# A change to a kernel

A Trainium2 kernel in raw Bass. Each change is traced through the code before it is run; then its result is given, and at the end why.

## The inputs

From the reference program:

~~~python
D_MODEL = 1024
BATCH = 1
SEQ = 512
DEPTH = 2
DEC_BATCH = 1
DEC_SEQ = 32
PAST_LEN = 256
CHUNK = 64
N_META = 16
A_HEADS = 8
A_NOPE = 64
A_ROPE = 32
A_V = 64
A_LORA = 256
ROPE_THETA = 10000.0
B_QHEADS = 8
B_KVHEADS = 2
B_G = B_QHEADS // B_KVHEADS
B_HD = 64
B_WINDOW = 128
B_WCHUNKS = B_WINDOW // CHUNK
C_HEADS = 4
C_DK = 128
C_DV = 256
C_LOWRANK = 16
C_TAU = 16.0
C_BLOCK = 16
D_FF = 4 * D_MODEL
N_BRANCH = 3
Q_BLOCK = 128
EPS = 1e-6
NEG = -1e30
SPLITS = (A_HEADS * A_NOPE, A_HEADS * A_ROPE, A_LORA, A_ROPE,
          B_QHEADS * B_HD, B_KVHEADS * B_HD, B_KVHEADS * B_HD,
          C_HEADS * C_DK, C_HEADS * C_DK, C_HEADS * C_DV, C_LOWRANK, C_HEADS * C_DV,
          N_BRANCH * D_MODEL)
D_IN = sum(SPLITS)
kernel_name = 'hybrid_mla_swa_gla_stream_step'
_drawn_inputs = setup_inputs
def setup_inputs(seed: int = 0) -> dict:
    key = jax.random.key(seed)
    ks = iter(jax.random.split(key, 32))
    def nrm(shape, scale=1.0):
        return scale * jax.random.normal(next(ks), shape, jnp.float32)
    def gain(shape):
        return 1.0 + 0.05 * jax.random.normal(next(ks), shape, jnp.float32)
    win = min(B_WINDOW, PAST_LEN)
    return {
        'x_prompt': nrm((BATCH, SEQ, D_MODEL)),
        'x_sample': nrm((DEC_BATCH, DEC_SEQ, D_MODEL)),
        'cache_A_ckv': nrm((DEPTH, DEC_BATCH, PAST_LEN, A_LORA)),
        'cache_A_krope': nrm((DEPTH, DEC_BATCH, PAST_LEN, A_ROPE)),
        'cache_A_meta_ckv': nrm((DEPTH, DEC_BATCH, N_META, A_LORA)),
        'cache_A_meta_krope': nrm((DEPTH, DEC_BATCH, N_META, A_ROPE)),
        'cache_B_k': nrm((DEPTH, DEC_BATCH, win, B_KVHEADS, B_HD)),
        'cache_B_v': nrm((DEPTH, DEC_BATCH, win, B_KVHEADS, B_HD)),
        'cache_B_meta_k': nrm((DEPTH, DEC_BATCH, N_META, B_KVHEADS, B_HD)),
        'cache_B_meta_v': nrm((DEPTH, DEC_BATCH, N_META, B_KVHEADS, B_HD)),
        'state_C': nrm((DEPTH, DEC_BATCH, C_HEADS, C_DK, C_DV), 0.5),
        'meta_tokens': nrm((N_META, D_MODEL)),
        'g_pre_mix': gain((DEPTH, D_MODEL)),
        'w_in': nrm((DEPTH, D_MODEL, D_IN), D_MODEL ** -0.5),
        'g_kv': gain((DEPTH, A_LORA)),
        'w_uk': nrm((DEPTH, A_LORA, A_HEADS, A_NOPE), A_LORA ** -0.5),
        'w_uv': nrm((DEPTH, A_LORA, A_HEADS, A_V), A_LORA ** -0.5),
        'b_sinks': nrm((DEPTH, B_QHEADS), 0.5),
        'w_alpha': nrm((DEPTH, C_LOWRANK, C_HEADS * C_DK), C_LOWRANK ** -0.5),
        'b_alpha': nrm((DEPTH, C_HEADS * C_DK), 0.1),
        'g_gla': gain((DEPTH, C_DV)),
        'w_up_a': nrm((DEPTH, A_HEADS * A_V, D_MODEL), (A_HEADS * A_V) ** -0.5),
        'w_up_b': nrm((DEPTH, B_QHEADS * B_HD, D_MODEL), (B_QHEADS * B_HD) ** -0.5),
        'w_up_c': nrm((DEPTH, C_HEADS * C_DV, D_MODEL), (C_HEADS * C_DV) ** -0.5),
        'w_out': nrm((DEPTH, D_MODEL, D_MODEL), D_MODEL ** -0.5),
        'g_post_mix': gain((DEPTH, D_MODEL)),
        'g_pre_mlp': gain((DEPTH, D_MODEL)),
        'w_ff1': nrm((DEPTH, D_MODEL, D_FF), D_MODEL ** -0.5),
        'w_ff2': nrm((DEPTH, D_FF, D_MODEL), D_FF ** -0.5),
        'g_post_mlp': gain((DEPTH, D_MODEL)),
    }
def setup_inputs(seed=0):
    import zlib
    import numpy as np
    out = dict(_drawn_inputs(seed))
    spreads = {}
    factors = {'b_sinks': 8.0}
    for name, (base, spread) in spreads.items():
        noise = np.random.default_rng([zlib.crc32(name.encode()), seed]).standard_normal(out[name].shape)
        drawn = base * np.exp(spread * noise) if base else spread * noise
        out[name] = jnp.asarray(drawn.astype(out[name].dtype))
    for name, factor in factors.items():
        out[name] = (out[name] * factor).astype(out[name].dtype)
    return out
~~~

## The kernel

This version passes the check below. Parts that the changes do not touch are left out, as marked.

~~~python
import concourse.bass as bass
from concourse import mybir
from contextlib import ExitStack
import numpy as np
F32 = mybir.dt.float32
F32R = mybir.dt.float32r
ALU = mybir.AluOpType
ACT = mybir.ActivationFunctionType
AX = mybir.AxisListType
P = 128
D = 1024
KD = D // P
SEQ, META, DEC = 512, 16, 32
T = SEQ + META + DEC
# ... lines 15 to 17 left out
PAST = 256
LORA, KL = 256, 2
# ... lines 20 to 23 left out
C_HEADS, C_DK, C_DV, C_LR = 4, 128, 256, 16
# ... lines 25 to 29 left out
META0, SAMP0 = SEQ, SEQ + META
MIXED = META + DEC
CKEYS = PAST + META
# ... lines 33 to 72 left out
NCONST = _at
# ... lines 74 to 84 left out
        self.count = {e: 0 for e in ("pe", "act", "dve", "pool")}
        self.known = known
        self.seen = {}
        self.layer = -1
    def done(self, engine, name=None):
        self.count[engine] += 1
        if name is not None:
            key = engine, self.layer, name
            assert key not in self.seen, key
            self.seen[key] = self.count[engine]
        return 1
    def mark(self, engine, name):
        self.seen[engine, self.layer, name] = self.count[engine]
    def at(self, engine, name, layer):
        if self.known is None:
            return 1
        return self.known[engine, layer, name]
def build(nc, io, known):
    st = Steps(known)
    ctx = ExitStack()
    with ctx:
# ... lines 106 to 109 left out
        def at(name, shape, dt, offset):
            size = 4 * int(np.prod(shape[1:]))
            assert offset + size <= 229344, (name, offset + size)
            return nc.alloc_sbuf_tensor_at(name, shape, dt, offset=offset)
# ... lines 114 to 117 left out
        row = 4 * T
# ... lines 119 to 121 left out
        r_x = region(8 * row)
# ... lines 123 to 127 left out
        work = place["next"]
# ... lines 129 to 148 left out
        const = at("const", [P, NCONST], F32, r_const)
        par = at("par", [P, DEPTH * NPARAM], F32, r_par)
        g_pre_mix = at("g_pre_mix", [P, DEPTH * KD], F32, r_gpre)
        def c_(name, rows=P):
            a, w = CONST[name]
            return const[0:rows, a:a + w]
# ... lines 155 to 183 left out
        gsq = at("gsq", [P, 2, T], F32, r_x)
        oh = at("oh", [P, 2, T], F32, r_x + 2 * row)
        vtok = at("vtok", [P, 6, 256], F32, r_x + 4 * row)
        qe = at("qe", [P, T], F32, r_x + 4 * row + 6144)
        gsig = sig
        cksq = at("cksq", [P, 2, T], F32, r_oc + 14 * row)
        ckv_off = 229344 - 2 * row
        assert wk["next"] <= ckv_off
        ckv = at("ckv", [P, KL, T], F32, ckv_off)
        tail_rows = at("tail_rows", [P, BLK + 1], F32, ckv_off - 96)
        q_cat = at("q_cat", [P, A_HEADS, T], F32, keep)
        oa_raw = at("oa_raw", [P, 4, 2, T], F32, keep)[:, :, 0, :]
        oa_lo = at("oa_lo", [P, 4, 2, T], F32R, keep)[:, :, 0, :]
        oa_hi = at("oa_hi", [P, 4, 2, T], F32R, keep)[:, :, 1, :]
        wk["next"] = keep + 8 * row
        k_cat, k_off = wt("k_cat", [P, A_HEADS, KCOLS])
# ... lines 200 to 208 stand in the diff
        wuk = at("wuk", [P, KL, 512], F32, p_off)
        wuv = at("wuv", [P, KL, 512], F32, p_off + 4096)
        ptf_off = wk["next"]
# ... lines 212 to 220 stand in the diff
        assert a_end <= ckv_off and p_off + 8192 + row + 4 * KCOLS <= ckv_off, a_end
        wk["next"] = keep + 8 * row
        ob_raw, ob_lo, ob_hi = split_set("ob", 4, wk["next"])
        wk["next"] += 8 * row
        qb = at("qb", [P, 4, T], F32, wk["next"])
        wk["next"] += 4 * row
        kb = at("kb", [P, T], F32, ckv_off)
        vb = at("vb", [P, T], F32, ckv_off + row)
# ... lines 229 to 239 left out
        ps = ctx.enter_context(nc.psum_tensor("att", [P, 6, 512], F32))
        S0, S1, M_, T0, T1, O_ = range(6)
        PAIRS = [slice(0, 2), slice(3, 5)]
        pe_done, act_done, dve_done, pool_done = (sem(n) for n in ("pe_done", "act_done", "dve_done", "pool_done"))
# ... lines 244 to 247 left out
        a_loaded = {n: sem(f"a_{n}_loaded") for n in ("w_uk", "a_ckv", "w_uv", "a_kr")}
        b_loaded = sem("b_cache_loaded")
        k_spread = sem("rope_keys_spread")
        mask_loaded = sem("mixed_mask_loaded")
# ... lines 252 to 256 left out
        last_stored, latent_stored = sem("last_stored"), sem("latent_stored")
        rtmp = at("rtmp", [P, T], F32, p_off + 8192)
        DENSE_BANKS = [dps[0][:, 0:HALF], dps[1][:, 0:HALF]] + [ps[:, b, 0:HALF] for b in (T0, T1, M_, O_)]
        TWO, THREE, SIX = range(2), (0, 1, 4), range(6)
        FOUR = (0, 1, 4, 5)
        OWN, PREV = (S0, T0), (S1, T1)
        eps = c_("eps")
        STATE_IN = [0, 1, 2, 3, 4, 6]
        STATE_OUT = [1, 2, 3, 4, 5, 7]
        VTOK_PAIRS = [(1, 2), (3, 4), (5,)]
        VTOK_BANKS = [M_, O_, T1]
        VA_TILES = [
# ... lines 269 to 275 stand in the diff
        PAIR = ((64, 32), (16, 8), (4, 2))
        PAIR_BANK = (S0, S1, T0)
        def level_of(m):
            a, n = LEVEL_AT[m]
            return level[:, a:a + n]
        def level_mask(m, rows, width):
            a = CONST["selrep"][0] + 64 * LEVELS.index(m)
            return const[0:rows, a:a + width].bitcast(mybir.dt.int32)
# ... lines 284 to 302 left out
        def program(block):
            H = (slice(0, HALF), slice(HALF, T))
            def A(e, n, layer=None):
                return st.at(e, n, st.layer if layer is None else layer)
# ... lines 307 to 623 left out
            TWO_MIXED = 64 + MIXED
# ... lines 625 to 651 left out
            def prob_view(j, i):
                nk = key_count("a", i)
                c0 = 2 * key_count("a", 0) if i == 4 else 0
# ... lines 655 to 663 left out
            def prob_mixed(j):
                c0 = 2 * key_count("a", 0)
# ... lines 666 to 670 left out
            def _(sp):
                xs = io["x"].rearrange("(k p) t -> p k t", p=P)
                def load_x(hf):
                    for g in range(2):
                        sp.dma_start(x[:, 4 * g:4 * g + 4, H[hf]], xs[:, 4 * g:4 * g + 4, H[hf]]).then_inc(x_loaded[2 * hf + g], 16)
                def load(l, u):
                    slot = slot_of[l, u]
                    sp.dma_start(wraw[slot][:, :], io["w"][l * NU + u]).then_inc(w_loaded[slot], 16)
                def spread_keys(l, first):
                    if first == 0:
                        sp.wait_ge(dve_done, A("dve", "rope k", l))
                        sp.wait_ge(a_loaded["a_kr"], 32 * (l + 1))
                    else:
                        sp.wait_ge(dve_done, A("dve", "qrot 1", l))
                        sp.wait_ge(act_done, A("act", "qraw 1", l))
                    for h in range(first, first + 4):
                        sp.dma_start(k_cat[64:128, h, :], k_rope[64:128, :]).then_inc(k_spread, 16)
                sp.dma_start(const[:, 0:CONST_FIRST], io["const"][:, 0:CONST_FIRST]).then_inc(ones_loaded, 16)
# ... lines 689 to 697 left out
                for to, of, w in ((CONST_FIRST, CONST_FIRST, d0 - CONST_FIRST), (d0 + META, d0, dw - META),
                                  (d0, d0 + dw - META, META), (d0 + dw, d0 + dw, CONST_LOADED - d0 - dw)):
                    sp.dma_start(const[:, to:to + w], io["const"][:, of:of + w]).then_inc(rest_loaded, 16)
                sp.dma_start(par[:, :].rearrange("p (a n) -> p a n", a=DEPTH), io["par"].rearrange("a p n -> p a n")).then_inc(par_loaded, 16)
                sp.wait_ge(rest_loaded, 64)
                sp.dma_start(w_alpha[96:112, :], io["w_alpha"][0]).then_inc(par_loaded, 16)
                for l, u in list(slot_of)[LAP:]:
                    if slot_before[l, u] is not None:
                        pl, pu = slot_before[l, u]
                        sp.wait_ge(pe_done, A("pe", f"dense {pu}", pl))
                    if (l, u) in guard_of:
                        gl, gu = guard_of[l, u]
                        sp.wait_ge(pe_done, A("pe", f"dense {gu}", gl))
                    load(l, u)
                    if UNITS[u] == ("cv", 4):
                        sp.wait_ge(dve_done, A("dve", "c 1", l))
                        sp.dma_start(io["c_out"][bass.ds(l, 1)].rearrange("a (k p) n -> p (a k) n", p=P), ckv[:, :, :]).then_inc(latent_stored, 16)
                    if UNITS[u] in (("gate_c", 0), ("up_c", 0)):
                        spread_keys(l, 0 if UNITS[u][0] == "gate_c" else 4)
                    if UNITS[u] == ("gate_c", 1):
# ... lines 718 to 735 stand in the diff
                    for g in range(2):
                        sp.wait_ge(dve_done, A("dve", f"x post_mlp {4 * g + 3} {hf}", DEPTH - 1))
                        sp.dma_start(ys[:, 4 * g:4 * g + 4, H[hf]], x[:, 4 * g:4 * g + 4, H[hf]]).then_inc(last_stored, 16)
                sp.wait_ge(last_stored, 64)
                sp.wait_ge(latent_stored, 32 * DEPTH)
            @block.tensor
            def _(pe):
# ... lines 743 to 752 left out
                def dense_unit(u, hfs):
# ... lines 754 to 763 left out
                    if kind == "qn" and n == 2:
                        pe.wait_ge(act_done, A("act", f"gla rstd {C_HEADS - 1}"))
# ... lines 766 to 839 left out
                def gla(h, s):
# ... lines 841 to 852 left out
                    if s == "p lev 0":
# ... lines 854 to 858 left out
                        for i, pair in enumerate(PAIR):
                            pe.wait_ge(dve_done, A("dve", f"gla lev {h} {i}"))
                            for n_, m in ((1, pair[1]), (0, pair[0])):
                                e = level_of(m)
                                rows = 64 if m == 64 else P
                                for sb in range(4):
                                    c0 = 256 * n_ + 64 * sb
# ... lines 866 to 947 left out
                def prep_a(s):
                    if s in ("square", "load", "load cache"):
                        return
                    if s == 0:
                        pe.wait_ge(act_done, A("act", "ckv sq"))
# ... lines 953 to 956 left out
                        mm.then_inc(pe_done, st.done("pe", "prep a 0"))
# ... lines 958 to 960 left out
                    if at_step >= 2:
                        e = prep_evac(PREP_A[at_step - 2])
                        pe.wait_ge(by_name[e], A(e, f"prep a {PREP_A[at_step - 2]}"))
                    elif s == 1:
                        pe.wait_ge(act_done, A("act", f"gla rstd {C_HEADS - 1}"))
                    else:
                        pe.wait_ge(act_done, A("act", f"gla oevac {C_HEADS - 1}"))
# ... lines 968 to 971 left out
                    elif s in (2, 3):
                        u = UIDX["qr", s - 2]
                        pe.wait_ge(dve_done, A("dve", f"evac {u} 0 1"))
                        for hf in range(2):
                            mm = pe.matmul(ps[:, pair + hf, 0:HALF], c_("perm"), qr[:, s - 2, H[hf]],
                                           start=True, stop=True)
                    elif s in (4, 5, 6, 7):
                        if s == 4:
                            pe.wait_ge(dve_done, A("dve", "c 1"))
                            pe.wait_ge(a_loaded["w_uk"], 16 * (l + 1))
                        for hf, (c0, n) in enumerate(((0, 256), (256, T - 256))):
                            for k in range(KL):
                                mm = pe.matmul(ps[:, pair + hf, 0:n], wuk[:, k, 128 * (s - 4):128 * (s - 4) + 128],
                                               ckv[:, k, c0:c0 + n], start=(k == 0), stop=(k == KL - 1))
                    elif s in (8, 9):
                        pe.wait_ge(a_loaded["a_ckv"], 16 * (l + 1))
                        for i in range(2):
                            n = 2 * (s - 8) + i
                            for k in range(KL):
                                mm = pe.matmul(ps[:, pair + i, 0:CKEYS], wuk[:, k, 128 * n:128 * n + 128],
# ... lines 992 to 997 stand in the diff
                                               start=(k == 0), stop=(k == KL - 1))
                    mm.then_inc(pe_done, st.done("pe", f"prep a {s}"))
                def scores(br, j):
                    _, t, i = JOBS[br][j]
                    if br == "a":
                        if j >= 1:
                            pe.wait_ge(dve_done, A("dve", f"a shift {j - 1}"))
                        if j == 0:
# ... lines 1006 to 1010 left out
                            for e, name in PREP_A_OVER:
                                pe.wait_ge({"act": act_done, "dve": dve_done, "pool": pool_done}[e], A(e, name))
                        for a in range(2):
# ... lines 1014 to 1017 left out
                            else:
                                pe.wait_ge(dve_done, A("dve", f"a mixed {j - 3}"))
# ... lines 1020 to 1029 left out
                def turn(br, j):
                    _, t, i = JOBS[br][j]
                    pe.wait_ge(pool_done, A("pool", f"{br} prob {j}"))
                    if j >= 1:
                        pe.wait_ge(dve_done, A("dve", f"{br} turned {j - 1}"))
                    if j >= 2 and j % 2:
                        pe.wait_ge(dve_done, A("dve", f"{br} o {j - 2}"))
                    pb = prob_view(j, i)
                    if br == "a":
                        for a in range(2):
                            for kt in range(i + 1):
                                c0 = a * META + 128 * kt
                                pe.transpose(ps[:, T0 + a, 128 * kt:128 * kt + 128], pb[:, a, c0:c0 + 128], c_("ident"))
                            if a == 1:
                                nk = key_count(br, i)
# ... lines 1045 to 1057 stand in the diff
                    second = slice(128, 256)
                    tiles = [(va[:, 0, :], lambda a: ptf[:, a, 0:256], both)]
                    if i == 1:
                        tiles += [(va[:, 1, :], lambda a: ptf[:, a, 384:512], second)]
                    else:
                        tiles += [(va[:, 1, :], lambda a: ptf[:, a, 256:512], both),
                                  (va[:, 2, :], lambda a: pt_third[:, a, :], both),
                                  (va[:, 3, :], lambda a: pt_last[:, a, :], second)]
                    if j == 1:
                        pe.wait_ge(meta_spread, 32 * (l + 1))
                    tiles += [(va_meta.rearrange("p t a n -> p (t a n)"), lambda a: ptm, both)]
                    dst = ps[:, O_, 0:256]
# ... lines 1070 to 1079 stand in the diff
                            mm = pe.matmul(dst[64 * a:64 * a + 64, cols], v[:, hc], pt(a),
                                           start=(n_ == 0), stop=(n_ == len(tiles) - 1), skip_group_check=True)
                    mm.then_inc(pe_done, st.done("pe", f"a values {j}"))
                def prep_b(s):
                    if s == 0:
                        pe.wait_ge(act_done, A("act", f"evac {UIDX['vb', 0]} 0 1"))
                        pe.wait_ge(dve_done, A("dve", f"a o {len(jobs) - 1}"))
                        for i in range(4):
                            pe.transpose(ps[:, T0, 128 * i:128 * i + 128], vb[:, 128 * i:128 * i + 128], c_("ident"))
                        pe.wait_ge(act_done, A("act", "b keys"))
                        for i in range(3):
                            pe.transpose(ps[0:META + CHUNK, T1, 128 * i:128 * i + 128], vb_keys[:, i, :], c_("ident"))
                        mm = pe.transpose(ps[0:MIXED, T1, 384:512], vb[:, META0:T], c_("ident"))
                        mm.then_inc(pe_done, st.done("pe", "b vtok"))
                def b_scores(i):
                    if i > 0:
                        pe.wait_ge(dve_done, A("dve", f"b turned {i - 1} 1"))
# ... lines 1097 to 1101 left out
                    for g in range(B_G):
                        qc = slice(128 * i, 128 * i + 128) if i < 4 else slice(META0, T)
                        rows = P if i < 4 else MIXED
                        for n_ in range(2):
                            for t in range(2):
                                r64 = slice(64 * t, 64 * t + 64)
                                if i < 4:
                                    first = max(128 * i - CHUNK, 0)
                                    o, key = ((0, kb[r64, META0:SAMP0]), (META, kb[r64, first:128 * i + 128]))[n_]
                                    c0 = 208 * (g % 2) + o
                                else:
                                    o, key = ((0, kb_c[r64, :]), (WIN + META, kb[r64, META0:T]))[n_]
                                    c0 = 192 * (g % 2) + o
# ... lines 1115 to 1117 left out
                def b_turn(i, t):
                    pe.wait_ge(pool_done, A("pool", f"b prob {i} {t}"))
                    pb = prob_b(i, t)
# ... lines 1121 to 1183 left out
            def _(act):
# ... lines 1185 to 1189 left out
                count = {"stored": 0}
# ... lines 1191 to 1197 left out
                def link(ins, name=None):
                    ins.then_inc(act_done, st.done("act", name))
                    act.wait_ge(act_done, st.count["act"])
# ... lines 1201 to 1391 left out
                def prep_a(s):
# ... lines 1393 to 1443 left out
                def att(br, j):
                    n = len(JOBS[br])
                    if j < n:
                        _, t, i = JOBS[br][j]
                        k, sc = 2, A_SCALE
                        for tile in tiles_of(br, i):
# ... lines 1450 to 1454 left out
                            pb = prob_view(j, tile)
                            w = pb.shape[2]
                            rows, s0 = P, 8
# ... lines 1458 to 1464 left out
                def b(i, what):
                    if what == "scores":
                        nk = key_count("b", i)
                        for t in range(2):
                            act.wait_ge(dve_done, A("dve", f"b max {i} {t}"))
                            pb = prob_b(i, t)
# ... lines 1471 to 1477 left out
                for l, step in order:
# ... lines 1479 to 1501 left out
                    elif step[0] == "prep_b":
                        if step[1] == 0:
                            act.wait_ge(pe_done, A("pe", f"a values {len(jobs) - 1}"))
                            act.wait_ge(act_done, A("act", f"evac {UIDX['vb', 0]} 0 1"))
                            meta = vb[:, META0:SAMP0].rearrange("p (a n) -> p a n", a=1).to_broadcast([P, 3, META])
# ... lines 1507 to 1538 left out
            def _(dve):
                def link(ins, name=None):
                    ins.then_inc(dve_done, st.done("dve", name))
                    dve.wait_ge(dve_done, st.count["dve"])
# ... lines 1543 to 1565 left out
                def evac(u, outs, hfs):
# ... lines 1567 to 1572 left out
                    for o in (range(outs_of(kind)[0]) if outs is None else outs):
                        for hf in hfs:
# ... lines 1575 to 1577 left out
                            if kind.startswith("gate"):
                                dve.wait_ge(act_done, A("act", f"gate ln {u} {hf}"))
                                s = sig[:, n % 2, c]
                                ins = dve.scalar_tensor_tensor(s, src, 0.0, s, ALU.min, ALU.subtract)
# ... lines 1582 to 1601 left out
                                    ins = dve.tensor_copy({"ckv": ckv, "qr": qr}[kind][:, n, c], src)
# ... lines 1603 to 1611 left out
                            elif kind == "up_c":
# ... lines 1613 to 1615 left out
                                ins = dve.tensor_tensor(y[:, n, c], sig[:, n % 2, c], src, ALU.mult)
                            elif kind in ("up_a", "up_b"):
                                dve.wait_ge(act_done, A("act", f"sig {UIDX['gate_' + kind[-1], n + o]} {hf}"))
                                ins = dve.tensor_tensor(sig[:, o, c], sig[:, o, c], src, ALU.mult)
                            elif kind == "ff2":
# ... lines 1621 to 1625 left out
                                else:
                                    if hf == 0:
                                        dve.wait_ge(dve_done, A("dve", f"evac {UIDX['ff2', n - 8]} 0 1"))
                                    ins = dve.tensor_tensor(facc[:, m, c], facc[:, m, c], src, ALU.add)
# ... lines 1630 to 1702 left out
                def gla(h, s):
# ... lines 1704 to 1713 left out
                    if s.startswith("v lev"):
# ... lines 1715 to 1719 left out
                        for m in PAIR[i]:
                            for (e0, e1), (t0, t1) in spans_of(m):
# ... lines 1722 to 1725 left out
                                ins = dve.tensor_tensor(e_late, e_late, q_late, ALU.mult)
# ... lines 1727 to 1819 left out
                def prep_a(s):
# ... lines 1821 to 1845 left out
                    if s >= 4 and prep_evac(s) == "dve":
# ... lines 1847 to 1858 left out
                        elif s < 10:
                            for a, r in ((0, slice(0, 64)), (1, slice(64, 128))):
                                h = 4 * (s - 8) + a
                                dve.tensor_copy(k_cat[0:64, h:h + 3:2, 0:CKEYS], ps[r, pair, 0:CKEYS]
                                                ).then_inc(dve_done, st.done("dve", f"prep a {s}" if a == 1 else None))
                        else:
                            for i, (_, _, n, dst) in enumerate(VA_TILES[s - 10]):
                                dve.tensor_copy(dst, ps[0:n, pair.start + i, :]).then_inc(dve_done, st.done("dve", f"prep a {s}" if i == len(VA_TILES[s - 10]) - 1 else None))
                def att(br, j, up):
                    n = len(JOBS[br])
                    if j < n:
                        _, t, i = JOBS[br][j]
                        pb = prob_view(j, i)
                        nk = key_count(br, i)
                        rows = P if i < 4 else MIXED
                        sm = stat[0:rows, j % 2, :]
                        dve.wait_ge(pe_done, A("pe", f"{br} scores {j}"))
                        if j >= 2:
                            dve.wait_ge(pe_done, A("pe", f"{br} turn {j - 2}"))
                            dve.wait_ge(pool_done, A("pool", f"{br} prob {j - 2}"))
                        if br == "a" and i < 4:
                            nf = 128 * (i + 1)
                            c0 = nf if i == 3 else META + nf
                            link(dve.memset(ps[0:CHUNK, S0:S1 + 1, c0 - CHUNK:c0], NEG))
                        if br == "a" and i < 3:
# ... lines 1884 to 1887 left out
                            dve.tensor_tensor(metas_of(j, i), ps[:, S0:S1 + 1, 0:META], mx.to_broadcast([P, 2, META]), ALU.subtract
                                              ).then_inc(dve_done, st.done("dve", f"a shift {j} {i}"))
                            if i > 0:
                                st.mark("dve", f"a shift {j}")
                        elif br == "a" and i == 3:
                            nf = nk - META
                            mt = ps[0:rows, M_, 0:32].rearrange("p (a n) -> p a n", a=2)
                            dve.tensor_reduce(sm[:, 0:2], ps[:, S0:S1 + 1, 0:nf], AX.X, ALU.max).then_inc(dve_done, st.done("dve"))
                            link(dve.tensor_reduce(sm[:, 2:4], mt, AX.X, ALU.max))
                            link(dve.tensor_tensor(sm[:, 4:6], sm[:, 0:2], sm[:, 2:4], ALU.max))
                            mx = sm[:, 4:6].rearrange("p (a n) -> p a n", n=1)
                            dve.tensor_tensor(frames_of(j, i), ps[:, S0:S1 + 1, 0:nf], mx.to_broadcast([P, 2, nf]), ALU.subtract).then_inc(dve_done, st.done("dve"))
                            dve.tensor_tensor(metas_of(j, i), mt, mx.to_broadcast([P, 2, META]), ALU.subtract
                                              ).then_inc(dve_done, st.done("dve", f"a shift {j} {i}"))
                            st.mark("dve", f"a shift {j}")
                        if br == "a" and i == 0:
                            pb = prob_mixed(j)
                            rows = TWO_MIXED
# ... lines 1906 to 1913 stand in the diff
                    if up is not None:
                        evac(up, [0], (0, 1))
                    if 1 <= j <= n:
                        jj = j - 1
                        _, t, i = JOBS[br][jj]
                        if jj >= 1 and jj % 2 == 0:
                            dve.wait_ge(pe_done, A("pe", f"{br} values {jj - 1}"))
                        dve.wait_ge(pe_done, A("pe", f"{br} turn {jj}"))
                        if br == "a":
                            turned = ps[:, T0:T1 + 1, :]
                            col = 128 * (i % 2)
                            for_two = ptf.rearrange("p a (k n) -> p a k n", k=2)[:, :, :, col:col + 128]
                            if i == 0:
                                dve.tensor_copy(ptf[:, :, 0:128], turned[:, :, 0:128]).then_inc(dve_done, st.done("dve"))
# ... lines 1928 to 1935 stand in the diff
                            if i >= 2:
# ... lines 1937 to 1943 stand in the diff
                        dve.tensor_copy(oa_raw[:, JOBS[br][jj][1], META0:T], ps[:, M_, 0:MIXED]
                                        ).then_inc(dve_done, st.done("dve", f"a mixed {jj}"))
                    if j >= 2 and j % 2:
                        jj = j - 2
                        _, t, i = JOBS[br][jj]
                        dve.wait_ge(pe_done, A("pe", f"{br} values {jj}"))
                        dve.tensor_copy(oa_raw[:, t, 128 * i - 128:128 * i + 128], ps[:, O_, 0:256]
                                        ).then_inc(dve_done, st.done("dve", f"a o {jj}"))
                    if j < n:
                        i = JOBS[br][j][2]
                        for tile in tiles_of(br, i):
                            s0, k = (2, 1) if tile == 4 else (0, 2)
                            sm = stat[0:P if tile < 4 else TWO_MIXED, j % 2, :]
# ... lines 1957 to 1959 left out
                def b(i, what, up):
                    rows = P if i < 4 else MIXED
                    if what == "scores":
                        nk = key_count("b", i)
                        dve.wait_ge(pe_done, A("pe", f"b scores {i}"))
                        for t in range(2):
                            pb = prob_b(i, t)
# ... lines 1967 to 1974 left out
                            if i == 0:
                                got = ps[:, OWN[t]:OWN[t] + 2, 0:416].rearrange("p b (g n) -> p b g n", g=2)[:, :, :, 0:META]
                                dve.tensor_copy(pb[:, :, 0:META].rearrange("p (b g) n -> p b g n", b=2), got).then_inc(dve_done, st.done("dve"))
# ... lines 1978 to 2052 left out
            def _(pool):
                def link(ins, name=None):
                    ins.then_inc(pool_done, st.done("pool", name))
                    pool.wait_ge(pool_done, st.count["pool"])
# ... lines 2057 to 2088 left out
                def gla(h, s):
# ... lines 2090 to 2099 left out
                    if s.startswith("v arg"):
# ... lines 2101 to 2104 left out
                        for m in PAIR[i]:
                            for (e0, e1), (t0, t1) in spans_of(m):
# ... lines 2107 to 2110 left out
                                ins = pool.tensor_tensor(e_late, b_late, ref, ALU.subtract)
                                done = m == PAIR[i][1] and t1 in (SEQ if m == 32 else T,)
                                ins.then_inc(pool_done, st.done("pool", f"gla arg {h} {i}" if done else None))
                    if s == "v end":
                        if h > 0:
                            pool.wait_ge(pe_done, A("pe", f"gla ktok {h - 1} 1"))
                        for a, w, b in ((0, 128, 4), (META0, META, 1), (SAMP0, DEC, 1)):
                            src = bc[:, a:a + w * b].rearrange("p (b t) -> p b t", b=b)
                            pool.tensor_tensor(kend[:, a:a + w * b].rearrange("p (b t) -> p b t", b=b),
                                               src[:, :, w - 1:w].to_broadcast([P, b, w]), src, ALU.subtract
                                               ).then_inc(pool_done, st.done("pool", f"gla kend {h}" if a == SAMP0 else None))
                        if h == 0:
                            pool.wait_ge(spilled, 16 * (l + 1))
                            pool.memset(vtok[:, 5, :], 0.0).then_inc(pool_done, st.done("pool", "gla tail zero"))
                def att(br, j):
                    n = len(JOBS[br])
                    if j < n:
                        _, t, i = JOBS[br][j]
                        k = 2
                        for tile in tiles_of(br, i):
                            pool.wait_ge(dve_done, A("dve", f"{br} rsum {j} {tile}"))
                            if tile == 4:
                                pb = prob_mixed(j)
                                rs = stat[0:TWO_MIXED, j % 2, 14:15].to_broadcast([TWO_MIXED, 320])
                            else:
                                pb = prob_view(j, tile)
                                rs = stat[:, j % 2, 12:14].rearrange("p (a n) -> p a n", n=1).to_broadcast([P, k, pb.shape[2]])
                            pool.tensor_tensor(pb, pb, rs, ALU.mult
                                               ).then_inc(pool_done, st.done("pool", f"{br} prob {j}" if tile == tiles_of(br, i)[-1] else None))
# ... lines 2140 to 2142 left out
                def b(i, what):
                    if what == "sums":
                        for t in range(2):
                            pool.wait_ge(dve_done, A("dve", f"b rsum {i} {t}"))
                            pb = prob_b(i, t)
                            rows, w = pb.shape[0], pb.shape[2]
                            rs = stat[0:rows, t, 12:16].rearrange("p (a n) -> p a n", n=1).to_broadcast([rows, B_G, w])
                            pool.tensor_tensor(pb, pb, rs, ALU.mult).then_inc(pool_done, st.done("pool", f"b prob {i} {t}"))
                    if what == "low":
                        lo_tile(ob_lo[:, :, BLOCKS[i]], ob_raw[:, :, BLOCKS[i]], ob_hi[:, :, BLOCKS[i]], f"ob lo {i}", f"ob hi {i}")
                for l, step in order:
                    st.layer = l
                    if step[0] in ("dense", "half", "after"):
                        evac(step[1], (0, 1) if step[0] == "dense" else (step[2],))
                    elif step[0] == "w" and (l, step[1]) not in on_dve:
                        w_lo(step[1])
                    elif step[0] == "masks":
                        level_masks()
                    elif step[0] == "gla":
                        gla(step[1], step[2])
# ... lines 2163 to 2172 stand in the diff
                    elif step[0] == "split_y":
                        for k in (step[1], step[1] + 1):
                            if y_engine_of_lo(k) == "pool":
                                lo_tile(oc_lo[:, k, :], y[:, k, :], oc_hi[:, k, :], f"y lo {k}", f"y hi {k}")
        with nc.Block() as block:
            program(block)
    return st.seen
def shape_constants():
    c = np.zeros((P, NCONST), np.float32)
    def put(name, value, rows=P):
        a, w = CONST[name]
        c[0:rows, a:a + w] = value
# ... lines 2185 to 2211 left out
    seen = (k // CHUNK <= q // CHUNK) & (k // CHUNK > q // CHUNK - WIN // CHUNK)
# ... lines 2213 to 2245 left out
        elif kind in ("up_a", "up_b"):
# ... lines 2247 to 2268 left out
OUTPUTS = {"y_out": (D, T), "c_out": (DEPTH, LORA, T), "kr_out": (DEPTH, A_ROPE, T),
# ... lines 2270 to 2272 left out
def kernel(**inputs):
# ... lines 2274 to 2276 left out
    two = range(DEPTH)
    t = lambda a: np.ascontiguousarray(np.swapaxes(a, -1, -2))
    a_ckv = np.concatenate([i["cache_A_ckv"][:, 0], i["cache_A_meta_ckv"][:, 0]], 1)
# ... lines 2280 to 2283 left out
    arrays = {
# ... lines 2285 to 2290 left out
        "a_ckv": t(a_ckv), "a_kr": np.tile(t(a_kr), (1, 4, 1)),
# ... lines 2292 to 2297 left out
    def program(known):
        nc = bacc.Bacc("TRN2", target_bir_lowering=False, num_devices=1)
        io = {k: nc.dram_tensor("in_" + k, v.shape, F32, kind="ExternalInput").ap() for k, v in arrays.items()}
        io.update({k: nc.dram_tensor("out_" + k, v, F32, kind="ExternalOutput").ap() for k, v in OUTPUTS.items()})
        io["x_spill"] = nc.dram_tensor("x_spill", (P, KD, T), F32, kind="Internal").ap()
# ... lines 2303 to 2316 left out
~~~

## The check

Each version is built for the chip and then run in the instruction-level simulator with its race detector on. The run must end, and the outputs must be finite and agree with the reference within bounds. A version can fail by a data race, a semaphore race, a deadlock, NaN or inf, wrong values, a read of memory that it has not written, or a refusal by the build. The simulator fills memory that was never written with NaN and refuses most reads of bytes that still belong to an earlier tile.

## Change 1, to the kernel above

~~~diff
--- before.py
+++ after.py
@@ -200,9 +200,9 @@
         qr = at("qr", [P, 2, T], F32, k_off + 6 * 4 * KCOLS)
         qcos = at("qcos", [P, T], F32, k_off + 4 * 4 * KCOLS)
         cct = at("cct", [P, KL, CKEYS], F32, r_x + 4 * row)
+        c_tail = at("c_tail", [P, KL, 128], F32, r_x + 4 * row + 2304)
         va, _ = wt("va", [P, 4, 512])
         va_48, _ = wt("va_48", [P, 512])
-        va_mix, va_cm = va_48[0:MIXED, :], va_48[64:64 + META, :]
         va_c, _ = wt("va_c", [P, 2, 512])
         p_off = wk["next"]
         prob = [wt(f"prob{i}", [P, 1056 + 2 * META * i])[0] for i in range(2)]
@@ -212,9 +212,8 @@
         ptf, _ = wt("ptf", [P, 2, 512])
         pt_last, _ = wt("pt_last", [P, 2, 128])
         pt_third = at("pt_third", [P, 2, 256], F32, r_r)
-        va_meta = at("va_meta", [2 * META, 4, 2, 64], F32, work)
-        ptm = prob[0][0:2 * META, 800:1056]
-        mixed_mask = at("mixed_mask", [P, 320], F32, work)
+        va_meta = at("va_meta", [P, 4, 2, 64], F32, work)
+        ptm = prob[0][:, 800:1056]
         stat, _ = wt("stat", [P, 2, 24])
         k_rope = at("k_rope", [P, KCOLS], F32, p_off + 8192 + row)
         a_end = wk["next"]
@@ -269,7 +268,7 @@
             [(ckv, 0, 128, va[:, 0, :]), (ckv, 128, 128, va[:, 1, :])],
             [(ckv, 256, 128, va[:, 2, :]), (ckv, 384, 128, va[:, 3, :])],
             [(cct, 0, 128, va_c[:, 0, :]), (cct, 128, 128, va_c[:, 1, :])],
-            [(cct, PAST, META, va_cm[:, :]), (ckv, META0, MIXED, va_mix[:, :])],
+            [(c_tail, 0, 128, va_48[:, :])],
         ]
         PREP_A = [1, 2, 3, 4, 5, 10, 11, 6, 7, 8, 9, 12, 13]
         PREP_A_OVER = [("act", "prep a 12"), ("dve", "prep a 13"), ("act", "qraw 1"), ("dve", "qrot 1")]
@@ -718,18 +717,18 @@
                         sp.wait_ge(dve_done, A("dve", "krot", l))
                         sp.dma_start(io["kr_out"][bass.ds(l, 1)].rearrange("a p n -> (a p) n"), kra[64:96, :]).then_inc(latent_stored, 16)
                     if UNITS[u] == ("up_c", 1):
-                        sp.wait_ge(latent_stored, 32 * (l + 1))
                         sp.wait_ge(pe_done, A("pe", f"gla z {C_HEADS - 1}", l))
                         m0 = CONST["mask_s"][0]
-                        sp.dma_start(mixed_mask[64:64 + MIXED, :], io["const"][0:MIXED, m0:m0 + 320]).then_inc(mask_loaded, 16)
+                        sp.dma_start(const[64:64 + MIXED, m0:m0 + 320], io["const"][0:MIXED, m0:m0 + 320]).then_inc(mask_loaded, 16)
                     if UNITS[u] == ("up_c", 2):
                         sp.wait_ge(dve_done, A("dve", "prep a 13", l))
                         sp.wait_ge(pool_done, A("pool", "meta zero", l))
-                        by_pair = va_mix[0:META, :].rearrange("p (t a n) -> p t a n", t=4, a=2)
+                        by_pair = va_48[META:2 * META, :].rearrange("p (t a n) -> p t a n", t=4, a=2)
                         for a in range(2):
                             sp.dma_start(va_meta[META * a:META * a + META, :, a, :], by_pair[:, :, a, :]).then_inc(meta_spread, 16)
                     if UNITS[u] == ("out", 0) and l + 1 < DEPTH:
                         sp.wait_ge(pe_done, A("pe", f"gla z {C_HEADS - 1}", l))
+                        sp.wait_ge(dve_done, A("dve", "a shift 12", l))
                         sp.dma_start(w_alpha[96:112, :], io["w_alpha"][l + 1]).then_inc(par_loaded, 16)
                 ys = io["y_out"].rearrange("(k p) t -> p k t", p=P)
                 for hf in range(2):
@@ -992,6 +991,8 @@
                                                cct[:, k, :], start=(k == 0), stop=(k == KL - 1))
                     else:
                         pe.wait_ge(a_loaded["w_uv"], 16 * (l + 1))
+                        if s == 13:
+                            pe.wait_ge(pool_done, A("pool", "latent tail"))
                         for i, (src, a, n, _) in enumerate(VA_TILES[s - 10]):
                             for k in range(KL):
                                 mm = pe.matmul(ps[0:n, pair + i, 0:512], src[:, k, a:a + n], wuv[:, k, :],
@@ -1045,13 +1046,15 @@
                                 mm = pe.transpose(ps[0:2 * META, O_, 256:384], prob[j % 2][:, nk - META:nk + META], c_("ident"))
                             if i == 0:
                                 n = 128 + TWO_MIXED
-                                for bank_, c0, at_c, w in ((T0, 0, 128, 128), (T0, 128, n, 128), (T1, CKEYS, 128, MIXED), (T1, PAST, n, META))[2 * a:2 * a + 2]:
+                                for bank_, c0, at_c, w in ((T0, 0, 128, 128), (T0, 128, n, 128), (T1, PAST, 128, META + MIXED))[2 * a:2 * a + 2]:
                                     mm = pe.transpose(ps[0:w, bank_, at_c:at_c + TWO_MIXED], prob_mixed(j)[:, c0:c0 + w],
                                                       const[0:TWO_MIXED, 0:TWO_MIXED])
                     mm.then_inc(pe_done, st.done("pe", f"{br} turn {j}"))
                 def values(j):
                     _, t, i = JOBS["a"][j]
                     pe.wait_ge(dve_done, A("dve", f"a turned {j}"))
+                    if j == 0:
+                        pe.wait_ge(pool_done, A("pool", "meta rest"))
                     if j >= 2 and i % 2:
                         pe.wait_ge(dve_done, A("dve", f"a o {j - 2}"))
                     both = slice(0, 256)
@@ -1070,10 +1073,9 @@
                     if i == 0:
                         dst, mixed = ps[:, M_, 0:MIXED], slice(0, MIXED)
                         turned = pt_third.rearrange("p a n -> p (a n)")
-                        def of_head(rows, n):
-                            return lambda a: turned[rows, TWO_MIXED * n + 64 * a:TWO_MIXED * n + 64 * a + MIXED]
-                        tiles = [(va_c[:, 0, :], of_head(slice(0, P), 0), mixed), (va_c[:, 1, :], of_head(slice(0, P), 1), mixed),
-                                 (va_mix[:, :], of_head(slice(0, MIXED), 2), mixed), (va_cm[:, :], of_head(slice(64, 64 + META), 3), mixed)]
+                        def of_head(n):
+                            return lambda a: turned[:, TWO_MIXED * n + 64 * a:TWO_MIXED * n + 64 * a + MIXED]
+                        tiles = [(va_c[:, 0, :], of_head(0), mixed), (va_c[:, 1, :], of_head(1), mixed), (va_48[:, :], of_head(2), mixed)]
                     for n_, (v, pt, cols) in enumerate(tiles):
                         for a in range(2):
                             hc = slice(64 * (2 * t + a), 64 * (2 * t + a) + 64)
@@ -1906,8 +1908,7 @@
                             sm = stat[0:rows, j % 2, :]
                             dve.wait_ge(mask_loaded, 16 * (l + 1))
                             both = ps[0:rows, S0, 144:464]
-                            dve.tensor_tensor(pb[0:64, :], both[0:64, :], c_("mask_s", 64), ALU.add).then_inc(dve_done, st.done("dve"))
-                            link(dve.tensor_tensor(pb[64:rows, :], both[64:rows, :], mixed_mask[64:rows, :], ALU.add), f"a shift {j}")
+                            link(dve.tensor_tensor(pb[:, :], both, c_("mask_s", rows), ALU.add), f"a shift {j}")
                             link(dve.tensor_reduce(sm[:, 6:7], pb[:, :], AX.X, ALU.max))
                             dve.tensor_tensor(pb[:, :], pb[:, :], sm[:, 6:7].to_broadcast([rows, 320]), ALU.subtract
                                               ).then_inc(dve_done, st.done("dve", f"a shift {j} 4"))
@@ -1928,8 +1929,7 @@
                                 flat = pt_third.rearrange("p a n -> p (a n)")
                                 n = TWO_MIXED
                                 dve.tensor_copy(flat[:, 0:2 * n], turned[:, 0, 128:128 + 2 * n]).then_inc(dve_done, st.done("dve"))
-                                dve.tensor_copy(flat[0:MIXED, 2 * n:3 * n], turned[0:MIXED, 1, 128:128 + n]).then_inc(dve_done, st.done("dve"))
-                                dve.tensor_copy(flat[64:64 + META, 3 * n:4 * n], turned[0:META, 1, 128 + n:128 + 2 * n]).then_inc(dve_done, st.done("dve"))
+                                dve.tensor_copy(flat[0:META + MIXED, 2 * n:3 * n], turned[0:META + MIXED, 1, 128:128 + n]).then_inc(dve_done, st.done("dve"))
                             else:
                                 dve.tensor_copy(for_two, turned[:, :, 0:256].rearrange("p a (k n) -> p a k n", k=2)
                                                 ).then_inc(dve_done, st.done("dve"))
@@ -1937,7 +1937,7 @@
                                 dve.tensor_copy(pt_third[:, :, col:col + 128], turned[:, :, 256:384]).then_inc(dve_done, st.done("dve"))
                             if i == 3:
                                 dve.tensor_copy(pt_last[:, :, :], turned[:, :, 384:512]).then_inc(dve_done, st.done("dve"))
-                            dve.tensor_copy(ptm[:, col:col + 128], ps[0:2 * META, O_, 256:384]).then_inc(dve_done, st.done("dve", f"a turned {jj}"))
+                            dve.tensor_copy(ptm[0:2 * META, col:col + 128], ps[0:2 * META, O_, 256:384]).then_inc(dve_done, st.done("dve", f"a turned {jj}"))
                     if j >= 2 and JOBS[br][j - 2][2] == 0:
                         jj = j - 2
                         dve.wait_ge(pe_done, A("pe", f"{br} values {jj}"))
@@ -2163,10 +2163,26 @@
                     elif step == ("prep_a", "load"):
                         pool.wait_ge(pe_done, A("pe", f"gla lev {C_HEADS - 1} 4"))
                         pool.memset(k_rope[:, :], 0.0).then_inc(pool_done, st.done("pool", "rope zero"))
+                    elif step == ("prep_a", 8):
+                        pool.wait_ge(a_loaded["a_ckv"], 16 * (l + 1))
+                        pool.wait_ge(dve_done, A("dve", "c 1"))
+                        pool.memset(c_tail[:, :, META + MIXED:P], 0.0).then_inc(pool_done, st.done("pool"))
+                        pool.tensor_copy(c_tail[:, :, 0:META], cct[:, :, PAST:CKEYS]).then_inc(pool_done, st.done("pool"))
+                        pool.tensor_copy(c_tail[:, :, META:META + MIXED], ckv[:, :, META0:T]).then_inc(pool_done, st.done("pool", "latent tail"))
                     elif step == ("prep_a", 9):
                         pool.wait_ge(pe_done, A("pe", "prep a 1"))
-                        pool.memset(va_meta.rearrange("p t a n -> p (t a n)"), 0.0).then_inc(pool_done, st.done("pool", "meta zero"))
+                        pool.memset(va_meta[0:2 * META].rearrange("p t a n -> p (t a n)"), 0.0).then_inc(pool_done, st.done("pool", "meta zero"))
                     elif step[0] == "att":
+                        if step[2] == 0:
+                            pool.wait_ge(latent_stored, 32 * (l + 1))
+                            pool.wait_ge(pool_done, st.count["pool"])
+                            for r in (slice(32, 64), slice(64, P)):
+                                link(pool.memset(va_meta[r].rearrange("p t a n -> p (t a n)"), 0.0))
+                            pool.wait_ge(dve_done, A("dve", f"gla out {C_HEADS - 1} 1"))
+                            link(pool.memset(pt_third[64:P].rearrange("p a n -> p (a n)")[:, 2 * TWO_MIXED:3 * TWO_MIXED], 0.0))
+                            pool.wait_ge(pe_done, A("pe", "prep a 13"))
+                            for r in (slice(32, 64), slice(64, P)):
+                                link(pool.memset(ptm[r, :], 0.0), "meta rest" if r.stop == P else None)
                         att(step[1], step[2])
                     elif step[0] == "b":
                         b(step[1], step[2])
~~~

### Trace

1. The hunks in order.
- Buffers: `c_tail` [P,2,128] is new at `r_x + 4 * row + 2304`. `va_48` is used whole, and `va_mix`/`va_cm` go.
- `va_meta` and `ptm` grow from 32 to 128 partitions. `mixed_mask` goes.
- `VA_TILES[3]` becomes one 128-column tile.
- SP: the mask DMA goes to `const[64:112, m0:m0+320]`, its `latent_stored` wait goes, the spread source is `va_48[16:32]`, and `w_alpha` waits on `a shift 12`.
- PE: waits on `latent tail` and `meta rest`. One T1 transpose 64 wide replaces two. There are three mixed tiles instead of four.
- DVE: one masked add over 112 rows, one copy of 64 rows, and `ptm[0:2 * META]`.
- Pool: builds `c_tail` at prep 8 and zeroes the rest of `va_meta`, `pt_third` and `ptm` at att 0.

2. Place of `c_tail`. `cct` takes 2·272·4 = 2176 bytes from r_x+4row. `c_tail` covers 2304 to 3328 and `qe` starts at 6144, so neither overlaps. It lies on `vtok`, whose blocks are 1024 bytes, so it hits blocks 2 and 3. Could the GLA still read them? Pool waits `a_loaded["a_ckv"]`, and that load itself overwrites blocks 0, 1 and part of 2. Pool also waits `c 1`. PE issues `prep a 1` only after `gla rstd 3`, and the outputs feeding that need blocks 1 to 5 of `vtok`. What the cache load waits for stands in omitted lines. The printed part points to a safe order.

3. Contents of `c_tail`. Columns 0:16 come from `cct[256:272]`, 16:64 from `ckv[512:560]`, and 64:128 are zero. All 128 columns are written. `latent tail` names the third Pool increment. PE waits for that at s == 13, and the DVE evacuation of 13 copies `ps[0:128, ...]` into `va_48`. So rows 0:16 are cache meta, 16:64 are meta plus sample, and 64:128 are exact zeros. The prompt's meta values are rows 16:32, which is what the new `by_pair` takes. A DMA may start at partition 16.

4. Does the PE wait close a cycle? Pool reaches prep 8 before prep 9 and needs only the load and `c 1`. PE already needs `c 1` at s == 4. `PREP_A` puts 8 before 13, so Pool depends on nothing after 13. No cycle is there.

5. Who overwrites `ckv` while Pool copies it? `kb` and `vb` sit on it. The old matmul 13 read the same `ckv` columns, so their writers had to follow PE 13, and PE 13 now follows Pool's copy. Restoring `x` had to follow the old 13's read of `cct`, and the new 13 reads `c_tail` in its place. Both orders carry over.

6. Transposes at i == 0. `TWO_MIXED` is 112. A head's mixed columns are 256 cache, 16 cache meta and 48 mixed, 320 in all. For a == 0 the slice gives the two T0 entries, at 128 and 240. For a == 1, `[2:4]` of a three-tuple gives (T1, 256, 128, 64). Output `ps[0:64, T1, 128:240]` takes columns 256:320, in the order cache meta then mixed, which matches `va_48`. DVE copies T0 columns 128:352 to flat 0:224 and T1 128:240 to flat 224:336 on rows 0:64. `of_head(2)` reads 224+64a for 48 columns, inside 336.

7. Rows 64:128 of flat 224:336 now enter a 128-row contraction. Before job 0 Pool zeroes them, and `values(0)` waits `meta rest`, issued later on Pool with links between. Jobs with i = 2 and 3 overwrite them with probabilities, so at j = 4 they are stale. Do they spoil the sum? The partner rows of `va_48` are exact zeros, and the stale values are finite probabilities, so the products are zero. Stale but harmless.

8. `ptm` is `prob[0][:, 800:1056]`. `prob[0]` serves even j, where i is 0 or 2. For i = 2, 2·400 = 800 columns end exactly at its start. For i = 0, 288 + 320 = 608. So rows 32:128 of `ptm` stay zero through the jobs. The bytes p_off+3200 to p_off+4224 overlap `wuk` and the first 128 bytes of `wuv`. The memset waits PE `prep a 13`, the last reader of `wuv`; the last reader of `wuk`, `prep a 9`, comes before it on PE. DVE writes only rows 0:32. j = 1 is the first reader, after PE passed `meta rest`.

9. `va_meta` rows 32:128 lie at `work` for 2048 bytes. `kra[64:96]` appears to lie there, which fits the old `latent_stored` wait before `mixed_mask`. Pool now waits `latent_stored >= 32 * (l + 1)`, two DMAs of 16 per layer, so only both complete can meet it. SP issues the `kr_out` DMA after `krot`, and after `spread_keys` waited `rope k`, so those DVE steps are ordered too. Rows 0:32 are zeroed in prep 9 and filled by the spread DMA, a disjoint row range. The memsets start at 32 with 32 rows and at 64 with 64 rows.

10. Zeroing `pt_third` at `r_r` waits DVE `gla out 3 1`. The other users of `r_r` are in omitted lines; DVE itself first writes there after that step.

11. The mask. DVE reads `c_("mask_s", 112)` as one operand at partition 0 beside one PSUM operand, which is legal for VectorE. Rows 0:64 are as before. Rows 64:112 come from the DMA, and `mask_loaded >= 16 * (l + 1)` covers it. What lived in those rows? The new `w_alpha` wait suggests that `w_alpha[96:112]` shares columns. SP waits `gla z 3` before the mask, and DVE `a shift 12` before the reload. Jobs of i == 0 are j = 0, 4, 8 and 12, so 12 is the last reader. The column map is left out.

12. Can SP's wait on `a shift 12` starve PE of weights? It stands after the load of `("out", 0)`. That unit consumes the attention result, so the units PE needs before job 12 come earlier in the list and are already loaded. No deadlock follows.

13. The removed `latent_stored` wait on SP also ordered later weight loads after the read of `ckv` by the `c_out` DMA, and `kb`/`vb` overwrite `ckv`. Is that order lost? Pool's wait at att 0 precedes `a prob 0`. PE `turn(0)` waits that, and DVE waits `turn 0` in its j = 1 step after `evac(up)`. So an evacuation into `kb` at j = 0 would not be covered by this chain, while one at j >= 2 is. SP stalls at the load of `("up_c", 2)` until `prep a 13`, so up_c units probably fill the first jobs, with `kb` and `vb` later. The unit order and the waits inside `evac` are omitted. This stays the main doubt.

14. Weighing. Values, widths, zero rows, NaN cover and semaphore counts all agree on the printed lines. The riskiest new access is the full-height read of `ptm` and `va_meta`, closed by `pool.wait_ge(latent_stored, ...)`, `prep a 13` and PE's `meta rest`. The ranked possible failure is a race on `ckv` or on the rows of `const` under the mask. Neither is shown, so the forecast is a pass.

Verdict before the run: it passes the check (chance of passing: 73 in 100).

### Result

The version passed the check. It also gave the right result on a Trainium2 chip.

## Why change 1 passed

A near version failed with a data race:

~~~text
RaceCondition: Serialization hazard (Pool instruction with Q7 core 2 writing SBUF partitions 32-47 then Pool instruction with Q7 core 0 writing SBUF partitions 32-47): the earlier instruction is Pool instruction #108 and engine Pool is only synchronized with Pool instructions through #101 when the current instruction issues; two Q7 cores both reading, or both writing, the same 16 SBUF partitions at the same time can corrupt data and hang the Pool engine (seen on trn2 hardware). Make the Pool engine wait for the earlier instruction's completion before it issues the current one.
Earlier instruction:
[cut]
~~~

From that version to this one:

~~~diff
--- before.py
+++ after.py
@@ -1054,4 +1054,6 @@
                     _, t, i = JOBS["a"][j]
                     pe.wait_ge(dve_done, A("dve", f"a turned {j}"))
+                    if j == 0:
+                        pe.wait_ge(pool_done, A("pool", "meta rest"))
                     if j >= 2 and i % 2:
                         pe.wait_ge(dve_done, A("dve", f"a o {j - 2}"))
@@ -1067,5 +1069,4 @@
                     if j == 1:
                         pe.wait_ge(meta_spread, 32 * (l + 1))
-                        pe.wait_ge(pool_done, A("pool", "meta rest"))
                     tiles += [(va_meta.rearrange("p t a n -> p (t a n)"), lambda a: ptm, both)]
                     dst = ps[:, O_, 0:256]
@@ -2175,6 +2176,12 @@
                         if step[2] == 0:
                             pool.wait_ge(latent_stored, 32 * (l + 1))
+                            pool.wait_ge(pool_done, st.count["pool"])
                             for r in (slice(32, 64), slice(64, P)):
-                                pool.memset(va_meta[r].rearrange("p t a n -> p (t a n)"), 0.0).then_inc(pool_done, st.done("pool", "meta rest" if r.stop == P else None))
+                                link(pool.memset(va_meta[r].rearrange("p t a n -> p (t a n)"), 0.0))
+                            pool.wait_ge(dve_done, A("dve", f"gla out {C_HEADS - 1} 1"))
+                            link(pool.memset(pt_third[64:P].rearrange("p a n -> p (a n)")[:, 2 * TWO_MIXED:3 * TWO_MIXED], 0.0))
+                            pool.wait_ge(pe_done, A("pe", "prep a 13"))
+                            for r in (slice(32, 64), slice(64, P)):
+                                link(pool.memset(ptm[r, :], 0.0), "meta rest" if r.stop == P else None)
                         att(step[1], step[2])
                     elif step[0] == "b":
~~~

The riskiest place is Pool against itself. The message gives the deciding rule: two Q7 cores may not both write the same 16 partitions unless Pool waits for the earlier instruction. The Trainium skill's GPSIMD page adds that consecutive Pool instructions are no barrier between cores.

Cores count from the operand's start. In a full-height instruction core 2 writes partitions 32-47. In `pool.memset(va_meta[r]...)` with `slice(32, 64)`, core 0 writes them. The message does not name #108; likely it is a full-height Pool write. Pool was synchronized only through #101. `latent_stored` tracks DMAs and carries no wait for that write.

This version adds `pool.wait_ge(pool_done, st.count["pool"])` before the first shifted memset. `link` then makes Pool wait after each of the memsets that follow it, so the start-0 multiply in `att` meets no unfinished memset either. The kernel before change 1 printed no such shifted memset there: its `va_meta` memset began at row 0 and had 32 rows.

The near version also lacked the memsets of `pt_third[64:P]` and `ptm` rows 32:128, which the full-height mixed and meta contractions now read. What that lack alone would do was not run. Here `meta rest`, awaited at `j == 0`, covers both.

The trace in hindsight. The outcome was reached, but the deciding hazard was not tested. Step 9 recorded that "The memsets start at 32 with 32 rows and at 64 with 64 rows" and stopped there; step 7 mentioned links without saying what they prevent. The wait on `st.count["pool"]` was never examined.

Steps 3, 6, 7 and 8 soundly closed the zero-row, width and stale-data risks. Steps 2, 10, 11 and 13 rested partly on left-out lines: the cache load's waits, the users of `r_r`, the column map and the unit order. The pass reports no race on `ckv` or on the mask rows in the simulator's run. Step 13's main doubt is settled there only, without showing which line orders the accesses.

To carry over. When a change adds Pool compute instructions whose operands start at a nonzero partition, count the Q7 cores from that start and check for a Pool wait on earlier, and before later, Pool instructions that touch the same partitions through other cores.
